# A change to a kernel

A Trainium2 kernel in raw Bass. Each change is traced through the code before it is run; then its result is given, and at the end why.

## The inputs

From the reference program:

~~~python
D_MODEL = 1024
BATCH = 1
SEQ = 512
DEPTH = 1
MEM_LEN = 256
N_MIXERS = 4
GROUP_WIDTH = D_MODEL // N_MIXERS
N_HEADS = 4
HEAD_DIM = GROUP_WIDTH // N_HEADS
GLA_KEY_DIM = HEAD_DIM // 2
GLA_LOWRANK = 16
GLA_GATE_NORM = 16.0
GDN_CONV = 4
CHUNK = 64
ROPE_BASE = 10000.0
XATTN_HEADS = 4
XATTN_HEAD_DIM = D_MODEL // XATTN_HEADS
D_FF = 2816
FFN_CONV = 3
EPS = 1e-6
IN_SPLITS = (
    GROUP_WIDTH, GROUP_WIDTH, GROUP_WIDTH, GROUP_WIDTH,
    GROUP_WIDTH, GROUP_WIDTH, GROUP_WIDTH, N_HEADS, N_HEADS, GROUP_WIDTH,
    N_HEADS * GLA_KEY_DIM, N_HEADS * GLA_KEY_DIM, GROUP_WIDTH, GLA_LOWRANK, GROUP_WIDTH,
    GROUP_WIDTH, GROUP_WIDTH, GROUP_WIDTH, GROUP_WIDTH,
)
IN_WIDTH = sum(IN_SPLITS)
DEPTH_2 = 2
RNN_WIDTH = 1024
RNN_BLOCKS = 16
RNN_CONV = 4
LRU_C = 8.0
NSA_HEADS = 16
NSA_KV_HEADS = 4
HEAD_DIM_2 = 64
GQA_REP = NSA_HEADS // NSA_KV_HEADS
CMP_BLOCK = 32
CMP_STRIDE = 16
CMP_HIDDEN = 128
SLC_BLOCK = 64
SLC_TOPK = 4
WINDOW = 256
Q_CHUNK = 64
SC_CONV = 3
def setup_inputs(seed=0):
    out = dict(first_inputs(seed))
    for name, value in second_inputs(seed + 1).items():
        if name != "x":
            out[name + "_2"] = value
    return out
def setup_inputs(seed=0):
    import zlib
    import numpy as np
    out = dict(_drawn_inputs(seed))
    spreads = {}
    factors = {'gdn_norm_w': 6.518,
     'gla_gk_bias': 8.0,
     'gla_norm_w': 6.05,
     'hgrn_norm_w': 5.979,
     'xattn_norm_w': 8.0,
     'mem_norm_w': 8.0,
     'norm_ffn_post_2': 3.081,
     'lru_b_r_2': 8.0,
     'lru_b_i_2': 7.516,
     'cmp_pe_k_2': 32.809,
     'cmp_pe_v_2': 8.0,
     'sc_conv_b_2': 6.023,
     'ffn_conv_b_2': 3.478,
     'ffn_norm_w': 8.0}
    for name, (base, spread) in spreads.items():
        noise = np.random.default_rng([zlib.crc32(name.encode()), seed]).standard_normal(out[name].shape)
        drawn = base * np.exp(spread * noise) if base else spread * noise
        out[name] = __import__('jax').numpy.asarray(drawn.astype(out[name].dtype))
    for name, factor in factors.items():
        out[name] = (out[name] * factor).astype(out[name].dtype)
    return out
~~~

## The kernel

This version passes the check below. Parts that the changes do not touch are left out, as marked.

~~~python
from contextlib import ExitStack
import numpy as np
import concourse.bass as bass
from concourse import mybir
ALU = mybir.AluOpType
ACT = mybir.ActivationFunctionType
F32 = mybir.dt.float32
F32R = mybir.dt.float32r
U32 = mybir.dt.uint32
I32 = mybir.dt.int32
AX_X = mybir.AxisListType.X
P = 128
T = 512
D = 1024
KT = D // P
MEM = 256
TT = T // P
FF = 2816
FT = FF // P
HEADS = 4
HD = 64
# ... lines 22 to 28 left out
RING = 6
HIGH = 3
SLOT_KT = 8
BANKS = 8
PRODUCT_BANKS = 4
# ... lines 34 to 49 left out
    at, where = 0, {}
# ... lines 51 to 112 left out
LEVELS = (1, 2, 4, 8, 16, 32, 64)
# ... lines 114 to 126 left out
        self.engine, self.semaphore, self.count = engine, semaphore, 0
# ... lines 128 to 131 left out
class Stage:
    def __init__(self, sync=None, tensor=None, scalar=None, vector=None, pool=None, **signals):
        self.sync, self.tensor, self.scalar, self.vector, self.pool = sync, tensor, scalar, vector, pool
        self.signals = signals
# ... lines 136 to 166 left out
        self.psum = ctx.enter_context(nc.psum_tensor("psum", [P, BANKS, T], F32))
# ... lines 168 to 175 left out
        self.tiles, self.first_tile = [], {}
# ... lines 177 to 199 left out
    def rounded(self, ap):
        tensor = ap.tensor
        if tensor.name not in self.aliases:
            self.aliases[tensor.name] = self.nc.alloc_sbuf_tensor_at(
                f"rounded_{tensor.name}", list(tensor.shape), F32R, offset=self.place[tensor.name])
        return bass.AP(tensor=self.aliases[tensor.name], offset=ap.offset, ap=ap.ap)
    def const(self, name):
        for table, where in self.tables:
            if name in where:
                a, b = where[name]
                return table[:, a:b]
    def vec(self, name):
        a, b = self.vec_at[name]
        return self.vecs[:, a:b]
    def chunks(self, name):
        return -(-PRODUCTS[name][1] // SLOT_KT)
    def load_weights(self, sp, first, last):
        for i in range(first, min(last, len(self.tiles))):
            name, j, k0, n = self.tiles[i]
            if i >= RING:
                sp.wait_ge(self.weights_used, i - RING + 1)
            sp.dma_start(self.ring[:, i % RING, 0:n, :], self.dram["w_" + name][j, :, k0:k0 + n, :]
                         ).then_inc(self.weights_landed[i % RING], 16)
    def load_ahead(self, sp, name):
        first = self.first_tile[name]
# ... lines 225 to 227 left out
    def split_weights(self, dve, name, j):
        self.split_until(dve, min(self.first_tile[name] + (j + 1) * self.chunks(name) + 2,
                   self.first_tile[{"mix_in": "mix_out", "ab_in": "ab_out"}[name]]
                   if name in ("mix_in", "ab_in") else len(self.tiles)))
    def split_until(self, dve, last):
        nc = self.nc
        for i in range(self.next_split, last):
            n = self.tiles[i][3]
            raw, high = self.ring[:, i % RING, 0:n, :], self.high[:, i % HIGH, 0:n, :]
            dve.wait_ge(self.weights_landed[i % RING], 16 * (i // RING + 1))
            if i >= HIGH:
                dve.wait_ge(self.weights_used, i - HIGH + 1)
            nc.vector.tensor_copy(self.rounded(high), raw).then_inc(self.weights_rounded, 1)
            dve.wait_ge(self.weights_rounded, i + 1)
            nc.vector.tensor_tensor(self.rounded(raw), raw, self.rounded(high), ALU.subtract).then_inc(self.weights_split, 1)
        self.next_split = max(last, self.next_split)
# ... lines 244 to 246 left out
        first, chunks = self.first_tile[name], self.chunks(name)
# ... lines 248 to 290 left out
def add_squares(k, pool, squared, added, width=T, tiles=KT):
# ... lines 292 to 303 left out
        self.summed, self.root, self.done = (k.sem(f"{name}_{s}") for s in ("summed", "root", "rstd"))
        self.bank, self.rstd = k.psum[:, BANKS - 1, 0:width], k.rstd[:, 0:width]
    def tensor(self):
        self.k.nc.tensor.matmul(self.bank, self.k.const("ones"), self.k.sum_sq[:, 0:self.width],
                                start=True, stop=True).then_inc(self.summed, 1)
    def vector(self, dve):
        dve.wait_ge(self.root, 1)
        self.k.nc.vector.reciprocal(self.rstd, self.rstd).then_inc(self.done, 1)
        dve.wait_ge(self.done, 1)
    def scalar(self, act):
        act.wait_ge(self.summed, 1)
        self.k.nc.scalar.activation(self.rstd, self.bank, ACT.Sqrt, bias=self.k.const("eps"), scale=1.0 / D
                                    ).then_inc(self.root, 1)
def load_root_table(k):
    k.nc.scalar.activation(k.roots[:, 0, 0:1], k.const("eps"), ACT.Sqrt)
def edge(k, name, before, first_gain, gain=None, shift=None, then=None, y=None):
    nc = k.nc
    squared, added, out = (before.signals[s] for s in ("squared", "added", "out"))
    summed, rooted, inverted, spread, renewed, resquared, counted, scaled, shifted, steps, done = (
        k.sem(f"{name}_{s}") for s in ("summed", "rooted", "inverted", "spread", "renewed", "resquared", "counted",
                                       "scaled", "shifted", "steps", "done"))
    SUMS, SPREAD = 4, 2
    ones = k.const("ones")
# ... lines 327 to 408 left out
    return Stage(tensor=tensor, scalar=scalar, vector=vector, renewed=renewed, done=done)
def double_edge(k, name, before, first_gain, gain, shift, then):
    nc = k.nc
    squared, added, squared_scaled, added_scaled, out = (before.signals[s] for s in (
        "squared", "added", "squared_scaled", "added_scaled", "out"))
    summed, rooted, inverted, spread, renewed, scaled, shifted, steps, done = (
        k.sem(f"{name}_{s}") for s in ("summed", "rooted", "inverted", "spread", "renewed", "scaled", "shifted",
                                       "steps", "done"))
    SUMS, SPREAD, SCALED = 4, 3, 0
    AHEAD = 3
    ones = k.const("ones")
# ... lines 420 to 427 left out
        last = (KT - 1) % 2
# ... lines 429 to 458 left out
    def vector(dve):
# ... lines 460 to 482 left out
        for j in range(KT + 1):
# ... lines 484 to 488 left out
            if j >= 1:
                dve.wait_ge(shifted, j)
                low = k.n_low[:, j - 1, :]
                nc.vector.scalar_tensor_tensor(k.rounded(low), low, shift[:, j - 1:j],
                                               k.rounded(k.n[:, j - 1, :]), ALU.add, ALU.subtract
                                               ).then_inc(done, 1)
    return Stage(tensor=tensor, scalar=scalar, vector=vector, renewed=renewed, done=done)
def keep_busy(k, pe, n):
    for _ in range(n):
        k.nc.tensor.matmul(k.psum[:, 1, 0:P], k.const("ident"), k.const("ones"), start=True, stop=True)
def memory_norm(k):
    nc = k.nc
    loaded, high, squared, added, done = (k.sem("mem_" + s) for s in ("loaded", "high", "squared", "added", "done"))
    gain = k.vec("mem_norm")
    squares = [k.scratch[:, 4 + i, 0:MEM] for i in range(2)]
    def sync(sp):
        sp.dma_start(k.mem, k.dram["mem_t"]).then_inc(loaded, 16)
    def scalar(act):
        act.wait_ge(loaded, 16)
        for j in range(KT):
            nc.scalar.activation(k.rounded(k.mem_high[:, j, :]), k.mem[:, j, :], ACT.Identity,
                                 scale=gain[:, j:j + 1]).then_inc(high, 1)
            if j >= 2:
                act.wait_ge(added, j - 1)
            nc.scalar.activation(squares[j % 2], k.mem[:, j, :], ACT.Square).then_inc(squared, 1)
    def pool(pool):
        for j in range(KT):
            pool.wait_ge(squared, j + 1)
            if j == 0:
                nc.gpsimd.tensor_copy(k.mem_sum, squares[0]).then_inc(added, 1)
# ... lines 519 to 532 stand in the diff
        k.sem("mem_" + s) for s in ("summed", "rooted", "inverted", "att_summed", "att_rooted", "att_inverted"))
    k_out, v_out = k.sem("mem_k_out"), k.sem("mem_v_out")
    bank = k.psum[:, BANKS - 1, :]
    def source(kk):
        return k.mem_high[:, kk, :], k.mem_low[:, kk, :]
# ... lines 538 to 540 left out
    def tensor(pe):
        pe.wait_ge(norm.signals["added"], KT)
        nc.tensor.matmul(bank[:, 0:MEM], k.const("ones"), k.mem_sum, start=True, stop=True).then_inc(summed, 1)
        pe.wait_ge(norm.signals["done"], KT)
        k.product(pe, "mem_k", source, MEM, k_out, banks_free=(before.signals["out"], KT))
        pe.wait_ge(before.signals["added"], KT)
        pe.wait_ge(rooted, 1)
        nc.tensor.matmul(bank, k.const("ones"), k.sum_sq[:], start=True, stop=True).then_inc(att_summed, 1)
        k.product(pe, "mem_v", source, MEM, v_out, banks_free=(k_out, KT))
    def scalar(act):
# ... lines 551 to 554 left out
        nc.scalar.activation(k.rstd, bank, ACT.Sqrt, bias=k.const("eps"), scale=1.0 / D).then_inc(att_rooted, 1)
    def vector(dve):
        k.split_weights(dve, "mem_k", -1)
        dve.wait_ge(rooted, 1)
        nc.vector.reciprocal(k.mem_rstd, k.mem_rstd).then_inc(inverted, 1)
        dve.wait_ge(inverted, 1)
        for name, dst, out in (("mem_k", k.mem_k, k_out), ("mem_v", k.mem_vt, v_out)):
            for j in range(KT):
                k.split_weights(dve, name, j)
                dve.wait_ge(k.weights_used, k.product_done(name, j))
                nc.vector.tensor_tensor(dst[:, j, :], k.psum[:, j % PRODUCT_BANKS, 0:MEM], k.mem_rstd, ALU.mult
                                        ).then_inc(out, 1)
                if name == "mem_v" and j == 1:
                    dve.wait_ge(att_rooted, 1)
                    nc.vector.reciprocal(k.rstd, k.rstd).then_inc(att_inverted, 1)
    return Stage(sync, tensor, scalar, vector, out=v_out, att_inverted=att_inverted)
# ... lines 571 to 589 left out
        k.product(pe, name, k.normed, T, out, between=turn_values, banks_free=(memory.signals["out"], KT))
# ... lines 591 to 594 left out
    def vector(dve):
        dve.wait_ge(memory.signals["att_inverted"], 1)
        for j in range(KT):
            k.split_weights(dve, name, j)
            dve.wait_ge(k.weights_used, k.product_done(name, j))
            nc.vector.tensor_tensor(k.z[:, j, :], k.psum[:, j % PRODUCT_BANKS, :], k.rstd, ALU.mult
                                    ).then_inc(out, 1)
    return Stage(sync, tensor, scalar, vector)
class Modulation:
    def __init__(self, k, name, first, n, per, tiles, cond, after=None):
        self.k, self.first, self.n, self.per, self.tiles, self.cond, self.after = k, first, n, per, tiles, cond, after
# ... lines 606 to 614 left out
        first, chunks = k.first_tile[name] + RING, k.chunks(name)
# ... lines 616 to 649 left out
def mixer_projection(k):
# ... lines 651 to 658 left out
    gain = k.vec("mix_norm")
# ... lines 660 to 682 left out
    with nc.Block() as block:
# ... lines 684 to 721 left out
                nc.tensor.matmul(root_bank, k.const("ones"), x_squares[j % HEADS], start=(j == 0),
                                 stop=(j == KT - 1)).then_inc(x_added, 1)
# ... lines 724 to 888 left out
        def _(dve):
# ... lines 890 to 953 left out
                    last = nc.vector.tensor_tensor_scan(k.cum[:, i, at], k.const("ones"), low[i][:, at], 0.0,
                                                        ALU.mult, ALU.add)
# ... lines 956 to 981 left out
            def grown_queries():
                dve.wait_ge(rows_risen, 4)
                dve.wait_ge(unit, 5)
                for m in range(2):
                    link(nc.vector.tensor_copy(
                        k.whole[:, m, :].unsqueeze(2),
                        k.qg[:, m, :].rearrange("p (c x) -> p c x", x=P)[:, :, P - 1:P]))
                    nc.vector.tensor_tensor(k.qg[:, m, :], k.qg[:, m, :], k.z[:, BQ + m, :], ALU.mult
                                            ).then_inc(masked, 1)
# ... lines 991 to 997 left out
            def low_part(j):
                dve.wait_ge(x_high, j + 1)
                nc.vector.scalar_tensor_tensor(k.rounded(k.n_low[:, j, :]), k.h[:, j, :], gain[:, j:j + 1],
                                               k.rounded(k.n[:, j, :]), ALU.mult, ALU.subtract
                                               ).then_inc(x_done, 1)
# ... lines 1003 to 1013 left out
            for j in range(n_out):
                k.split_weights(dve, name, j)
                dve.wait_ge(k.weights_used, k.product_done(name, j))
                bank = k.psum[:, j % PRODUCT_BANKS, :]
# ... lines 1018 to 1059 left out
def mixers(k):
# ... lines 1061 to 1065 left out
    picked, nb_used, q_kept, xs, x_new, xt_new = (
        k.sem("dx_" + s) for s in ("picked", "nb_used", "q_kept", "xs", "x_new", "xt_new"))
# ... lines 1068 to 1072 left out
    squared, summed, rooted, scaled, spread, valued, rounded, finished = (
        k.sem("hn_" + s) for s in ("squared", "summed", "rooted", "scaled", "spread", "valued", "rounded",
                                   "finished"))
    steps, asteps = k.sem("mx_steps"), k.sem("mx_asteps")
    D0, G0 = 0, 4
    z = k.z
    top = len(LEVELS) - 1
    D_STEPS = top * HEADS
# ... lines 1081 to 1084 left out
    DIAG, BIG, CROSS_A, CROSS_B, VALUES = -1, 5, 6, 7, 8
# ... lines 1086 to 1091 left out
    def blocks(a):
        return a.rearrange("p (c x) -> p c x", x=P)
    def tile_rows(hh, width):
        return slice(width * hh, width * hh + width)
# ... lines 1096 to 1102 stand in the diff
    SUM_BANK = (G0,) * 6 + (G0 + 2,) * 2
    SPREAD_BANK = (G0 + 1, G0, G0 + 1, G0, G0 + 1, G0, G0 + 3, G0 + 2)
    def norm_sums(pe, i):
        pe.wait_ge(squared, i + 1)
        if i in (4, 5):
# ... lines 1108 to 1116 stand in the diff
        n = 1 if i < 4 else i // 2
        pe.wait_ge(scaled, n)
        if i in (2, 3, 4):
            pe.wait_ge(valued, i - 1)
        for c in range(TT):
            for s in range(2):
                col = 8 * i + 2 * c + s
                last = nc.tensor.matmul(k.psum[head_rows(s), SPREAD_BANK[i], c * P:(c + 1) * P],
                                        k.rstd[:, col:col + 1].broadcast_to([P, HD]), k.const("ident"),
# ... lines 1126 to 1143 stand in the diff
            if x:
                pe.wait_ge(taken, x)
            for i in range(4):
                t, g = (RV, BV, CV, DI)[2 * x + i // 2], i % 2
                for q in range(4):
                    last = nc.tensor.transpose(
                        k.psum[:, G0 + i, q * P:(q + 1) * P],
                        z[:, t + q % 2, (2 * g + q // 2) * P:(2 * g + q // 2 + 1) * P], k.const("ident"))
            last.then_inc(filled, 1)
        def key_products(other):
            for m in range(2):
                if other == BQ:
                    pe.wait_ge(weighted, 2 * m + 2)
                for c in range(TT):
                    cols = slice(c * P, (c + 1) * P)
# ... lines 1159 to 1174 left out
        def ret_values(i):
            m, j = divmod(i, TT)
            pe.wait_ge(ret_weighted, 2 * i + 2)
            for s in range(2):
# ... lines 1179 to 1185 stand in the diff
            pe.wait_ge(picked, h + 1)
            pe.wait_ge(weighted, HEADS + h + 1)
            for c in range(TT):
                cols = slice(c * P, (c + 1) * P)
                last = nc.tensor.transpose(k.psum[:, D0 + h, cols], k.nb[h][:, cols], k.const("ident"))
            last.then_inc(nb_used, 1)
        def below(i):
# ... lines 1193 to 1197 left out
            for c in range(TT):
                cols = slice(c * P, (c + 1) * P)
                last = nc.tensor.matmul(k.psum[:, D0 + i % 2, cols], k.nb[h][:, cols], k.inv_n[:, h, cols],
                                        start=True, stop=True)
            last.then_inc(nb_used, 1)
        def update(i):
            n, h = divmod(i, HEADS)
            pe.wait_ge(q_kept, i - HEADS + 1)
            pe.wait_ge(xt_new, i)
            if n < top:
# ... lines 1208 to 1218 stand in the diff
            cum, tq, tk, width, heads = units[u]
# ... lines 1220 to 1226 left out
            for c in range(TT):
                for i in range(4):
                    cols = slice(c * P + 32 * i, c * P + 32 * i + 32)
# ... lines 1230 to 1234 left out
        def big(u):
# ... lines 1236 to 1240 left out
            for c in range(TT):
                for i in range(2):
                    at = c * P + HD * i
# ... lines 1244 to 1255 left out
        def cross(u, s):
# ... lines 1257 to 1270 left out
        def values(mixer):
            pe.wait_ge(merged, 4 if mixer == 2 else 12)
            for m in range(2):
                bank = G0 + m + (2 if mixer == 3 else 0)
                for j in range(TT):
# ... lines 1276 to 1282 left out
                    for s in range(2):
                        h = 2 * m + s
                        v = k.v_tok[:, mixer, j, h * HD:(h + 1) * HD]
                        at, n = ((0, 3 * P), (4 * P, 2 * P), (3 * P, P))[j]
# ... lines 1287 to 1289 left out
        def use(x):
            u, s = uses[x]
            pe.wait_ge(taken, TURNS + x)
            if s < BIG:
                small(u, s)
            elif s == BIG:
                big(u)
            elif s in (CROSS_A, CROSS_B):
                cross(u, s)
            else:
                values(2 if u == 0 else 3)
        def scan_keys(c):
            cols = slice(c * P, (c + 1) * P)
            pe.wait_ge(s_ready, c + 1)
            for h in range(HEADS):
                last = nc.tensor.matmul(k.psum[:, D0 + h % 2, (h // 2) * HD:(h // 2 + 1) * HD],
                                        z[head_rows(h), BK + h // 2, cols],
                                        k.state[head_rows(h), h // 2, :], start=True, stop=True)
            last.then_inc(ks, 1)
        def scan_solve(c):
# ... lines 1310 to 1316 stand in the diff
            cols = slice(c * P, (c + 1) * P)
            pe.wait_ge(u_ready, c + 1)
            if c < TT - 1:
                for h in range(HEADS):
                    at = 256 + (h // 2) * HD
                    last = nc.tensor.matmul(k.psum[head_rows(h), D0 + 1, at:at + HD],
# ... lines 1323 to 1351 left out
        for x in range(D_STEPS):
            if x + 1 < D_STEPS:
                below(HEADS + x + 1)
# ... lines 1355 to 1379 stand in the diff
        link = Link(act, asteps)
# ... lines 1381 to 1386 left out
        def beta_scale(h):
            act.wait_ge(weighted, h + 1)
            for c in range(TT):
                i = c * HEADS + h
                cols = slice(c * P, (c + 1) * P)
# ... lines 1392 to 1397 left out
        def q_keep(i):
            act.wait_ge(nb_used, i + 1)
            if i >= HEADS + 2:
                act.wait_ge(xs, i - HEADS - 1)
            nc.scalar.copy(k.q_sb[:, i % 2, :], k.psum[:, D0 + i % 2, :]).then_inc(q_kept, 1)
# ... lines 1403 to 1437 left out
        def cross_keep(u, s):
            heads = units[u][4]
            act.wait_ge(filled, use_at(u, s) + 1)
            at, n = (0, 4 * P) if s == CROSS_A else (4 * P, 2 * P)
# ... lines 1442 to 1444 left out
        def values_keep(u):
            act.wait_ge(filled, use_at(u, VALUES) + 1)
            mixer = 2 if u == 0 else 3
            bank = G0 if u == 0 else G0 + 2
            nc.scalar.copy(k.o[:, 2 * mixer:2 * mixer + 2, :], k.psum[:, bank:bank + 2, :]).then_inc(taken, 1)
        def after_use(x):
# ... lines 1451 to 1476 left out
        def high_part(i):
            act.wait_ge(valued, i + 1)
            j = MIX_ORDER[i]
            nc.scalar.copy(k.rounded(k.mix_high[j]), k.mix_low[j]).then_inc(rounded, 1)
# ... lines 1481 to 1488 left out
        for x in range(D_STEPS):
            if x + 1 < D_STEPS:
                q_keep(HEADS + x + 1)
            after_use(x)
        act.wait_ge(picked, HEADS * len(LEVELS))
# ... lines 1494 to 1496 left out
        after_use(D_STEPS)
        after_use(D_STEPS + 1)
# ... lines 1499 to 1525 stand in the diff
            if n >= 1:
                pool.wait_ge(nb_used, i - 3)
# ... lines 1528 to 1541 left out
        nc.gpsimd.memset(k.diag[:], 0.0).then_inc(cleared, 1)
# ... lines 1543 to 1559 left out
    def vector(dve):
        link = Link(dve, steps)
        def weight(kind, h):
# ... lines 1563 to 1567 left out
            else:
                nc.vector.tensor_tensor(k.ratio[:, h, :], k.psum[:, D0 + h, :], k.ratio[:, h, :], ALU.mult
                                        ).then_inc(weighted, 1)
        def ret_weight(i):
            m, j = divmod(i, TT)
            dve.wait_ge(ret_scored, i + 1)
# ... lines 1574 to 1580 stand in the diff
        def first_inverse(h):
            eye = k.const("ident").unsqueeze(1).broadcast_to([P, TT, P])
# ... lines 1583 to 1589 stand in the diff
            dve.wait_ge(xs, i - HEADS + 1)
            if n < top:
                dve.wait_ge(x_new, i - 3)
# ... lines 1593 to 1599 stand in the diff
            if t >= 2:
                dve.wait_ge(qs_ready, t - 1)
                dve.wait_ge(ks_ready, t - 1)
            b = LEVELS[n]
            g = units[u][0].rearrange("p (c x) -> p c x", x=2 * b)
            nc.vector.tensor_tensor(e[t % 2].rearrange("p (c x) -> p c x", x=2 * b), g,
                                    g[:, :, b - 1:b].broadcast_to([P, T // (2 * b), 2 * b]),
                                    ALU.subtract).then_inc(diffed, 1)
        def grown_queries(t):
            u = t // 7
            dve.wait_ge(decayed, t + 1)
            if t >= 2:
                dve.wait_ge(filled, level_use(t - 2) + 1)
            nc.vector.tensor_tensor(qs[t % 2], z[:, units[u][1], :], e[t % 2], ALU.mult).then_inc(qs_ready, 1)
        def take(u, s):
# ... lines 1615 to 1627 left out
        def cross_ends(u):
            if u:
                dve.wait_ge(filled, use_at(u - 1, CROSS_B) + 1)
            g = blocks(units[u][0])
# ... lines 1632 to 1642 stand in the diff
                                    ).then_inc(crossable, 1)
        def use(x):
            u, s = uses[x]
            if s == DIAG:
                grown_queries(7 * u)
                difference(7 * u + 1)
                take(u, s)
# ... lines 1650 to 1662 left out
        def scan_rest(c):
            v = k.v_tok[:, 1, c, :].rearrange("p (h d) -> p h d", d=HD)
            r4 = r.rearrange("p (h d) -> p h d", d=HD)
            if c == 0:
                nc.vector.tensor_copy(r4, v).then_inc(r_ready, 1)
                return
            dve.wait_ge(ks, c)
            link(nc.vector.tensor_tensor(
                r.rearrange("p (g o d) -> p o g d", g=2, o=2),
                k.psum[:, D0:D0 + 2, 0:2 * HD].rearrange("p o (g d) -> p o g d", g=2),
                k.gamma_tok[:, c * HEADS:(c + 1) * HEADS].rearrange("p (g o) -> p o g", g=2)
                .unsqueeze(3).broadcast_to([P, 2, 2, HD]), ALU.mult))
            nc.vector.tensor_tensor(r4, v, r4, ALU.subtract).then_inc(r_ready, 1)
        def scan_solved(c):
            dve.wait_ge(solved, c + 1)
            if c >= 1:
                dve.wait_ge(done_out, c)
            nc.vector.tensor_tensor(
                u_.rearrange("p (h d) -> p h d", d=HD),
                k.psum[:, D0, 256:512].rearrange("p (h d) -> p h d", d=HD),
                k.beta[:, c * HEADS:(c + 1) * HEADS].unsqueeze(2).broadcast_to([P, HEADS, HD]),
                ALU.mult).then_inc(u_ready, 1)
        def scan_state(c):
            dve.wait_ge(grown, c + 1)
            dve.wait_ge(done_out, c + 1)
            for m in range(2):
                step = nc.vector.scalar_tensor_tensor(
                    k.state[:, m, :], k.state[:, m, :], k.whole[:, m, c:c + 1],
                    k.psum[:, D0 + 1, 256 + m * HD:256 + (m + 1) * HD], ALU.mult, ALU.add)
                if m == 0:
                    link(step)
            step.then_inc(s_ready, 1)
# ... lines 1695 to 1698 left out
        def norm_scale(n):
            a, b = groups[n]
            dve.wait_ge(rooted, n + 1)
            nc.vector.reciprocal(k.rstd[:, 8 * a:8 * b], k.rstd[:, 8 * a:8 * b]).then_inc(scaled, 1)
        def norm_value(i):
            low = k.mix_low[MIX_ORDER[i]]
            dve.wait_ge(spread, i + 1)
            nc.vector.tensor_tensor(low, low, k.psum[:, SPREAD_BANK[i], :], ALU.mult).then_inc(valued, 1)
        def low_part(i):
            j = MIX_ORDER[i]
            dve.wait_ge(rounded, i + 1)
            nc.vector.tensor_tensor(k.rounded(k.mix_low[j]), k.mix_low[j], k.rounded(k.mix_high[j]),
                                    ALU.subtract).then_inc(finished, 1)
# ... lines 1712 to 1716 left out
        difference(0)
        for i in range(RETS):
            ret_weight(i)
            if i in (4, 6):
# ... lines 1721 to 1780 stand in the diff
    squared_scaled, added_scaled = (k.sem(f"{name}_{s}_scaled") for s in ("squared", "added"))
    def sync(sp):
        if mod is not None:
# ... lines 1784 to 1795 left out
    def scalar(act):
# ... lines 1797 to 1800 left out
        for j in range(KT):
            act.wait_ge(out, j + 1)
            if j >= 2:
                act.wait_ge(added, j - 1)
# ... lines 1805 to 1810 left out
    def pool(pool):
# ... lines 1812 to 1814 left out
        for j in range(KT - 1):
            for squares, total, ready, done in ((k.squares, k.sum_sq[:], squared, added),
                                                (k.scaled_squares, k.rstd, squared_scaled, added_scaled)):
                pool.wait_ge(ready, j + 1)
                if j == 0:
                    nc.gpsimd.tensor_copy(total, squares[:, 0, :]).then_inc(done, 1)
                else:
                    pool.wait_ge(done, j)
                    nc.gpsimd.tensor_tensor(total, total, squares[:, j % 2, :], ALU.add).then_inc(done, 1)
    def vector(dve):
        link = Link(dve, steps)
        k.split_weights(dve, name, -1)
        for j in range(KT):
# ... lines 1828 to 1835 left out
            if gain is not None:
                dve.wait_ge(out, j + 1)
# ... lines 1838 to 1843 stand in the diff
    nc = k.nc
# ... lines 1845 to 1848 left out
    with nc.Block() as block:
        @block.tensor
        def _(pe):
# ... lines 1852 to 1874 left out
        def _(dve):
# ... lines 1876 to 1889 left out
        def _(act):
# ... lines 1891 to 1907 left out
    mixed, moved, xsteps = k.sem("xa_mixed"), k.sem("xa_moved"), k.sem("xa_steps2")
    with nc.Block() as block:
        @block.tensor
        def _(pe):
# ... lines 1912 to 1919 left out
        def _(act):
# ... lines 1921 to 1929 left out
def ffn_up(k, idx, before=None):
    nc = k.nc
    name = f"up_{idx}"
    both = idx == 0
# ... lines 1934 to 2022 left out
    return Stage(sync, tensor, scalar, vector, out=out, n_out=2 * FT, hid_done=hid_done)
def plain_product(k, name, rhs, y, mod=None, before=None):
    nc = k.nc
    out, squared, added = (k.sem(f"{name}_{s}") for s in ("out", "squared", "added"))
# ... lines 2027 to 2049 left out
        add_squares(k, pool, squared, added, tiles=KT - 1)
    def vector(dve):
        for j in range(-1, KT):
            k.split_weights(dve, name, j)
            if mod is not None and j >= 0:
                mod.sums(dve, j)
        if mod is not None:
            mod.finish(dve)
    return Stage(sync, tensor, scalar, vector, pool, squared=squared, added=added, out=out)
# ... lines 2059 to 2062 left out
def ab_front(k, before):
# ... lines 2064 to 2095 left out
    ROT_BANK = (4, 5, 6, 7, 4, 5, 6, 7, 4, 5, 6, 7)
# ... lines 2097 to 2121 left out
            nc.tensor.matmul(k.psum[:, (6, 4)[kind], 0:1], pe_sums[:, kind, :], k.const("ones")[:, 0:1],
                             start=True, stop=True).then_inc(hid, 1)
# ... lines 2124 to 2156 left out
                                           k.z[:, tile + i % 2, at:at + P], k.const("ident"))
# ... lines 2158 to 2243 left out
        k.product(pe, name, k.normed, T, out, between=between, inputs_ready=before.signals["done"],
                  lead=3)
# ... lines 2246 to 2315 left out
        def high_part(i):
            act.wait_ge(multiplied, i + 1)
            nc.scalar.copy(k.rounded(k.z[:, XR + i, :]), lru_t[i]).then_inc(halved, 1)
# ... lines 2319 to 2440 left out
            link(nc.vector.tensor_tensor(t3, t3, k.const("earlier").unsqueeze(1).broadcast_to([P, NG, 64]),
                                         ALU.mult))
# ... lines 2443 to 2477 left out
        def low_part(i):
            dve.wait_ge(halved, i + 1)
            link(nc.vector.tensor_tensor(k.rounded(k.z[:, GR + i, :]), lru_t[i], k.rounded(k.z[:, XR + i, :]),
                                         ALU.subtract))
# ... lines 2482 to 2559 left out
    scored, biased, maxed, risen, normed, turned, kept, mixed, moved, steps = (
        k.sem("sa_" + s) for s in ("scored", "biased", "maxed", "risen", "normed", "turned", "kept",
                                   "mixed", "moved", "steps"))
# ... lines 2563 to 2567 left out
        first = 0 if b == 0 else max(0, i - 2)
# ... lines 2569 to 2715 left out
    out, padded, steps, done, hid_done = (k.sem("sc_" + s) for s in ("out", "padded", "steps", "done", "hid_done"))
# ... lines 2717 to 2755 left out
    return Stage(sync, tensor, scalar, vector, out=out, n_out=3 * KT, hid_done=hid_done)
# ... lines 2757 to 2763 left out
def build(nc, dram, wheres, vec_at):
    with ExitStack() as ctx:
# ... lines 2766 to 2771 left out
        k.high = k.sb("high", [P, HIGH, SLOT_KT, P])
# ... lines 2773 to 2783 left out
        with ExitStack() as first:
            k.tables.append((k.sb("consts_1", [P, dram["consts_1"].shape[1]], ctx=first), wheres[1]))
            k.masks = k.sb("masks", [P, len(LEVELS), P], ctx=first)
            with ExitStack() as a:
                k.z = k.sb("z1", [P, 31, T], ctx=a)
                upper = k.sb("upper", [P, 12, T], ctx=a)
                with ExitStack() as b:
# ... lines 2791 to 2802 left out
                    k.next_stages()
# ... lines 2804 to 2816 stand in the diff
                    k.nb = [k.z[:, BV, :], k.z[:, BV + 1, :], k.n[:, 2, :], k.n[:, 3, :]]
                    k.mix_low = [k.z[:, t + i, :] for t in (RG, BG, CG, DG) for i in range(2)]
                    k.mix_high = [k.z[:, t, :] for t in (DF, DF + 1, RQ, RQ + 1, CQ, CK, DQ, DQ + 1)]
                    k.mix_gain = [1.0, 1.0] + [k.vec(s) for s in ("gdn_norm", "gla_norm", "hgrn_norm")
                                               for _ in range(2)]
                    delta = mixers(k)
                def memory_rows(tiles):
                    return tiles.rearrange("p a (b x) -> p (a b) x", x=MEM)
                k.mem, k.mem_high, k.mem_low = (memory_rows(upper[:, 4 * i:4 * i + 4, :]) for i in range(3))
                k.mem_rstd, k.mem_sum = (k.scratch[:, 2 + i, 0:MEM] for i in range(2))
                k.mem_k, k.mem_vt = memory_rows(k.z[:, 0:4, :]), memory_rows(k.z[:, 24:28, :])
# ... lines 2828 to 2834 stand in the diff
                together(k, delta, norm, mixed, memory, queries(k, memory, mixed))
                k.next_stages()
                cross_attention(k)
                together(k, Stage(pool=k.clear_previous), residual_product(k, "att_o", lambda kk: (k.att_high[:, kk, :], k.att_low[:, kk, :]),
                                             k.vec("ffn_norm")))
# ... lines 2840 to 2851 left out
        at = dram["consts_2"].shape[1]
# ... lines 2853 to 2861 left out
        norm = double_edge(k, "ab_norm", down, k.vec("final_norm"), mod_part(k, 0, 1), mod_part(k, 0, 0), "ab_in")
        together(k, Stage(pool=k.clear_previous), up, down, norm, ab_front(k, norm))
        idle = k.high[:, :, :, :].rearrange("p a b x -> p (a b x)")
# ... lines 2865 to 2873 left out
        mixed = plain_product(k, "ab_out", lambda kk: (
# ... lines 2875 to 2889 left out
        together(k, Stage(pool=k.clear_previous), mixed, norm_1, up_1, down_1, norm_2, short, short_out, norm_3, up_2, down_2, norm_4,
                 store_output(k, norm_4))
# ... lines 2892 to 2904 left out
def tiled(w):
    kk, n = w.shape
# ... lines 2907 to 2922 left out
    for i, (table, _) in enumerate(tables):
# ... lines 2924 to 2993 left out
    at, vec_at = 0, {}
# ... lines 2995 to 3000 left out
def program(nc, arrays, wheres, vec_at):
    dram = {name: nc.dram_tensor("in_" + name, v.shape, mybir.dt.from_np(v.dtype), kind="ExternalInput").ap()
            for name, v in arrays.items()}
    dram["out"] = nc.dram_tensor("out_t", (P, KT, T), F32, kind="ExternalOutput").ap()
# ... lines 3005 to 3014 left out
~~~

## The check

Each version is built for the chip and then run in the instruction-level simulator with its race detector on. The run must end, and the outputs must be finite and agree with the reference within bounds. A version can fail by a data race, a semaphore race, a deadlock, NaN or inf, wrong values, a read of memory that it has not written, or a refusal by the build. The simulator fills memory that was never written with NaN and refuses most reads of bytes that still belong to an earlier tile.

## Change 1, to the kernel above

~~~diff
--- before.py
+++ after.py
@@ -519,14 +519,11 @@
             else:
                 pool.wait_ge(added, j)
                 nc.gpsimd.tensor_tensor(k.mem_sum, k.mem_sum, squares[j % 2], ALU.add).then_inc(added, 1)
-    def vector(dve):
-        k.split_weights(dve, "mix_out", -1)
-        for j in range(KT):
-            dve.wait_ge(high, j + 1)
-            nc.vector.scalar_tensor_tensor(k.rounded(k.mem_low[:, j, :]), k.mem[:, j, :], gain[:, j:j + 1],
-                                           k.rounded(k.mem_high[:, j, :]), ALU.mult, ALU.subtract
-                                           ).then_inc(done, 1)
-    return Stage(sync=sync, scalar=scalar, vector=vector, pool=pool, added=added, done=done)
+    def low_part(dve, j):
+        dve.wait_ge(high, j + 1)
+        nc.vector.scalar_tensor_tensor(k.rounded(k.mem_low[:, j, :]), k.mem[:, j, :], gain[:, j:j + 1],
+                                       k.rounded(k.mem_high[:, j, :]), ALU.mult, ALU.subtract).then_inc(done, 1)
+    return Stage(sync=sync, scalar=scalar, pool=pool, added=added, done=done, low_part=low_part)
 def memory_projections(k, norm, before):
     nc = k.nc
     summed, rooted, inverted, att_summed, att_rooted, att_inverted = (
@@ -1096,7 +1093,7 @@
     e = [k.scratch[:, i, :] for i in range(2)]
     qs = [k.scratch[:, 2 + i, :] for i in range(2)]
     kk_s = [k.scratch[:, 4 + i, :] for i in range(2)]
-    fwd, bwd, late = k.cross[:, 0, :], k.cross[:, 1, :], k.cross[:, 2, 0:3 * P]
+    fwd, bwd, late = k.cross[0], k.cross[1], k.cross[2][:, 0:3 * P]
     r, u_ = k.sum_sq[:, 0:256], k.sum_sq[:, 256:512]
     groups = ((0, 4), (4, 6), (6, 8))
     square_rooms = k.nt + [k.scratch[:, i, :] for i in range(4)]
@@ -1108,9 +1105,10 @@
             pe.wait_ge(valued, 4)
         if i in (6, 7):
             pe.wait_ge(taken, TURNS + len(uses))
-        pair = k.const("head_ones")[:, 0:P:HD]
+        pair = k.const("head_ones")[:, HD - 1:P]
         for c in range(TT):
-            last = nc.tensor.matmul(k.psum[:, SUM_BANK[i], 8 * i + 2 * c:8 * i + 2 * c + 2],
+            at = 8 * i + 2 * c
+            last = nc.tensor.matmul(k.psum[:, SUM_BANK[i], at:at + HD + 1],
                                     square_rooms[i][:, c * P:(c + 1) * P], pair, start=True, stop=True)
         last.then_inc(summed, 1)
     def norm_spread(pe, i):
@@ -1126,18 +1124,15 @@
                                         start=True, stop=True)
         last.then_inc(spread, 1)
     def last_norms(pe, kk):
-        if kk == 0:
-            for i in (6, 7):
-                norm_sums(pe, i)
-        if kk == 2:
+        if kk == 1:
             for i in (6, 7):
                 norm_spread(pe, i)
     def sync(sp):
         first = k.first_tile["mix_out"]
-        sp.wait_ge(nb_used, HEADS * len(LEVELS))
-        k.load_weights(sp, first, first + 1)
+        sp.wait_ge(xs, HEADS * top)
+        k.load_weights(sp, first, first + 2)
         sp.wait_ge(filled, use_at(2, VALUES) + 1)
-        k.load_weights(sp, first + 1, first + RING)
+        k.load_weights(sp, first + 2, first + RING)
         sp.wait_ge(done_out, TT)
     def tensor(pe):
         def turn(x):
@@ -1179,7 +1174,7 @@
                 h = 2 * m + s
                 last = nc.tensor.matmul(k.psum[head_rows(s), G0 + 2 + m, j * P:T],
                                         k.v_tok[:, 0, j, h * HD:(h + 1) * HD],
-                                        k.ret_w[:, 2 * (i % 2) + s, 0:T - j * P],
+                                        k.ret_w[2 * (i % 2) + s][:, 0:T - j * P],
                                         start=(j == 0), stop=(j == TT - 1))
             last.then_inc(ret_mixed, 1)
         def first_inverse(h):
@@ -1208,11 +1203,11 @@
                 pe.wait_ge(x_new, i)
                 for c in range(TT):
                     cols = slice(c * P, (c + 1) * P)
-                    nc.tensor.matmul(k.psum[:, D0 + 2, cols], k.inv_t[:, h, cols], k.q_sb[:, i % 2, cols],
+                    nc.tensor.matmul(k.psum[:, D0 + 2, cols], k.inv_t[h][:, cols], k.q_sb[:, i % 2, cols],
                                      start=True, stop=True)
             for c in range(TT):
                 cols = slice(c * P, (c + 1) * P)
-                last = nc.tensor.matmul(k.psum[:, D0 + 3, cols], k.q_sb[:, i % 2, cols], k.inv_t[:, h, cols],
+                last = nc.tensor.matmul(k.psum[:, D0 + 3, cols], k.q_sb[:, i % 2, cols], k.inv_t[h][:, cols],
                                         start=True, stop=True)
             last.then_inc(xs, 1)
         def small(u, s):
@@ -1310,7 +1305,7 @@
             cols = slice(c * P, (c + 1) * P)
             pe.wait_ge(r_ready, c + 1)
             for h in range(HEADS):
-                last = nc.tensor.matmul(k.psum[:, D0, 256 + h * HD:256 + (h + 1) * HD], k.inv_t[:, h, cols],
+                last = nc.tensor.matmul(k.psum[:, D0, 256 + h * HD:256 + (h + 1) * HD], k.inv_t[h][:, cols],
                                         r[:, h * HD:(h + 1) * HD], start=True, stop=True)
             last.then_inc(solved, 1)
         def scan_out(c):
@@ -1355,25 +1350,45 @@
             update(HEADS + x)
             use(x)
         pe.wait_ge(xt_new, HEADS * len(LEVELS))
-        for c in range(TT):
-            if c >= 1:
-                scan_keys(c)
-                use(D_STEPS + c)
-            if c >= 2:
-                norm_spread(pe, 2 * c - 3)
-            scan_solve(c)
-            if c == 0:
-                use(D_STEPS)
-                for i in range(4):
-                    norm_sums(pe, i)
-            elif c == 1:
-                norm_spread(pe, 0)
-            elif c == 2:
-                norm_spread(pe, 2)
-            scan_out(c)
-        use(D_STEPS + TT)
+        def busy(n, bank=D0 + 3):
+            for _ in range(n):
+                nc.tensor.matmul(k.psum[:, bank, 3 * P:T], k.const("ident"), k.const("ones"), start=True, stop=True)
+        scan_solve(0)
+        busy(3)
+        scan_out(0)
+        busy(4)
+        scan_keys(1)
+        use(D_STEPS)
+        scan_solve(1)
+        norm_sums(pe, 0)
+        scan_out(1)
+        norm_sums(pe, 1)
+        scan_keys(2)
+        busy(6)
+        use(D_STEPS + 1)
+        scan_solve(2)
+        norm_sums(pe, 2)
+        scan_out(2)
+        norm_sums(pe, 3)
+        scan_keys(3)
+        use(D_STEPS + 2)
+        scan_solve(3)
+        busy(3)
+        scan_out(3)
+        norm_spread(pe, 0)
+        use(D_STEPS + 3)
+        norm_spread(pe, 1)
+        busy(3, D0 + 1)
+        norm_spread(pe, 2)
+        busy(3, D0 + 1)
+        norm_spread(pe, 3)
+        use(D_STEPS + 4)
         for i in (4, 5):
             norm_sums(pe, i)
+        busy(8, D0 + 1)
+        for i in (6, 7):
+            norm_sums(pe, i)
+        busy(4, D0 + 1)
         for i in (4, 5):
             norm_spread(pe, i)
     def scalar(act):
@@ -1499,27 +1514,23 @@
         norm_root(0)
         act.wait_ge(ks_ready, 21)
         after_use(D_STEPS + 2)
-        high_part(0)
-        after_use(D_STEPS + 3)
-        high_part(1)
-        high_part(2)
         act.wait_ge(done_out, TT)
         for m in range(2):
             nc.scalar.copy(k.o[:, 2 + m, :], k.psum[:, D0 + 2 + m, :]).then_inc(delta_kept, 1)
+        after_use(D_STEPS + 3)
         act.wait_ge(delta_kept, 2)
         for i in (4, 5):
             square(i)
+        for i in range(4):
+            high_part(i)
         after_use(D_STEPS + 4)
         act.wait_ge(taken, TURNS + len(uses))
         for i in (6, 7):
             square(i)
-        high_part(3)
         norm_root(1)
-        high_part(4)
-        high_part(5)
         norm_root(2)
-        high_part(6)
-        high_part(7)
+        for i in range(4, KT):
+            high_part(i)
     def pool(pool):
         def pick(i):
             n, h = divmod(i, HEADS)
@@ -1574,7 +1585,7 @@
             if i >= 2:
                 dve.wait_ge(ret_mixed, i - 1)
             for s in range(2):
-                nc.vector.tensor_tensor(k.ret_w[:, 2 * (i % 2) + s, 0:T - j * P],
+                nc.vector.tensor_tensor(k.ret_w[2 * (i % 2) + s][:, 0:T - j * P],
                                         k.psum[:, G0 + s, 0:T - j * P],
                                         k.const(f"decay{2 * m + s}")[:, 0:T - j * P], ALU.mult
                                         ).then_inc(ret_weighted, 1)
@@ -1583,7 +1594,7 @@
             dve.wait_ge(nb_used, h + 1)
             nc.vector.tensor_tensor(blocks(k.inv_n[:, h, :]), eye, blocks(k.psum[:, D0 + h, :]), ALU.subtract
                                     ).then_inc(x_new, 1)
-            nc.vector.tensor_tensor(blocks(k.inv_t[:, h, :]), eye, blocks(k.nb[h]), ALU.subtract
+            nc.vector.tensor_tensor(blocks(k.inv_t[h]), eye, blocks(k.nb[h]), ALU.subtract
                                     ).then_inc(xt_new, 1)
         def update(i):
             n, h = divmod(i, HEADS)
@@ -1593,7 +1604,7 @@
                 nc.vector.tensor_tensor(k.inv_n[:, h, :], k.inv_n[:, h, :], k.psum[:, D0 + 2, :],
                                         ALU.subtract).then_inc(x_new, 1)
             dve.wait_ge(xt_new, i - 3)
-            nc.vector.tensor_tensor(k.inv_t[:, h, :], k.inv_t[:, h, :], k.psum[:, D0 + 3, :],
+            nc.vector.tensor_tensor(k.inv_t[h], k.inv_t[h], k.psum[:, D0 + 3, :],
                                     ALU.subtract).then_inc(xt_new, 1)
         def difference(t):
             u, n = divmod(t, 7)
@@ -1632,11 +1643,15 @@
             nc.vector.tensor_tensor(blocks(bwd), g[:, :, P - 1:P].broadcast_to([P, TT, P]), g, ALU.subtract
                                     ).then_inc(ends, 1)
         def cross_scale(u):
+            cross_multiply(u)
+            cross_part(u)
+        def cross_multiply(u):
             cum, tq, tk, width, heads = units[u]
             dve.wait_ge(factors, 2 * u + 2)
             link(nc.vector.tensor_copy(k.mark[:, 2:4], fwd[:, 2 * P - 1:T - 1:P]))
             link(nc.vector.tensor_tensor(fwd, fwd, z[:, tq, :], ALU.mult))
             link(nc.vector.tensor_tensor(bwd, bwd, z[:, tk, :], ALU.mult))
+        def cross_part(u):
             link(nc.vector.tensor_copy(late[:, 0:P], fwd[:, 2 * P:3 * P]))
             link(nc.vector.tensor_scalar(late[:, P:2 * P], fwd[:, 3 * P:T], k.mark[:, 3:4], None, ALU.mult))
             nc.vector.tensor_scalar(late[:, 2 * P:3 * P], bwd[:, 0:P], k.mark[:, 2:3], None, ALU.mult
@@ -1721,60 +1736,66 @@
                 first_inverse(i // 2 - 2)
         first_inverse(2)
         first_inverse(3)
-        for x in range(D_STEPS):
+        for x in range(D_STEPS - 1):
             update(HEADS + x)
             use(x)
         scan_rest(0)
-        use(D_STEPS)
+        update(HEADS + D_STEPS - 1)
+        grown_queries(18)
         scan_solved(0)
+        difference(19)
+        scan_state(0)
+        take(2, 3)
+        scan_rest(1)
+        cross_multiply(2)
+        grown_queries(19)
+        scan_solved(1)
+        difference(20)
+        take(2, 4)
+        scan_state(1)
+        scan_rest(2)
+        cross_part(2)
+        grown_queries(20)
         dve.wait_ge(ret_kept, 2)
         gate(0)
-        scan_state(0)
-        scan_rest(1)
-        use(D_STEPS + 1)
         gate(1)
-        scan_solved(1)
+        scan_solved(2)
+        scan_state(2)
+        scan_rest(3)
         norm_scale(0)
         dve.wait_ge(taken, TURNS + uses.index((0, VALUES)) + 1)
         gate(2)
-        scan_state(1)
-        scan_rest(2)
-        use(D_STEPS + 2)
-        norm_value(0)
-        scan_solved(2)
+        scan_solved(3)
         gate(3)
-        norm_value(1)
-        scan_state(2)
-        scan_rest(3)
-        use(D_STEPS + 3)
-        norm_value(2)
-        scan_solved(3)
+        for i in range(2):
+            norm_value(i)
         k.split_until(dve, k.first_tile["mix_out"] + 1)
+        for i in range(2, 4):
+            norm_value(i)
+        k.split_until(dve, k.first_tile["mix_out"] + 2)
         low_part(0)
-        norm_value(3)
         low_part(1)
         low_part(2)
         dve.wait_ge(delta_kept, 2)
         for i in (4, 5):
             gate(i)
-        norm_scale(1)
         low_part(3)
         dve.wait_ge(taken, TURNS + len(uses))
         for i in (6, 7):
             gate(i)
-        for i in (4, 5):
-            norm_value(i)
-        k.split_until(dve, k.first_tile["mix_out"] + 2)
+        norm_scale(1)
+        norm_value(4)
+        norm_scale(2)
+        norm_value(5)
         for i in (4, 5):
             low_part(i)
-        norm_scale(2)
         for i in (6, 7):
             norm_value(i)
         for i in (6, 7):
             low_part(i)
     return Stage(sync, tensor, scalar, vector, pool, finished=finished, last_norms=last_norms)
 def residual_product(k, name, rhs, gain=None, mod=None, before=None, next_gain=None,
-                     mixed=None):
+                     mixed=None, memory=None):
     nc = k.nc
     out, squared, added, steps, done = (k.sem(f"{name}_{s}") for s in ("out", "squared", "added", "steps",
                                                                        "done"))
@@ -1838,6 +1859,8 @@
                 link(nc.vector.tensor_scalar(k.n_low[:, j, :], k.h[:, j, :], gain[:, j:j + 1], None,
                                              ALU.mult))
                 split(k, link, k.n[:, j, :], k.n_low[:, j, :]).then_inc(done, 1)
+            if memory is not None:
+                memory.signals["low_part"](dve, j)
     return Stage(sync, tensor, scalar, vector, pool, squared=squared, added=added, out=out, done=done,
                  squared_scaled=squared_scaled, added_scaled=added_scaled)
 def cross_attention(k):
@@ -2804,13 +2827,13 @@
                     k.o = k.n
                     k.v_tok = k.n_low[:, :, :].rearrange("p (m a) (b x) -> p m (a b) x", m=4, x=256)
                     idle = k.ring[:, :, :, :].rearrange("p a b x -> p (a b x)")
-                    k.inv_n = idle[:, 0:HEADS * T].rearrange("p (h x) -> p h x", h=HEADS)
-                    k.diag = idle[:, HEADS * T:2 * HEADS * T].rearrange("p (h c x) -> p h c x", h=HEADS, c=TT)
-                    k.ret_w = idle[:, 2 * HEADS * T:3 * HEADS * T].rearrange("p (h x) -> p h x", h=HEADS)
+                    k.inv_n = idle[:, 2 * T:6 * T].rearrange("p (h x) -> p h x", h=HEADS)
+                    k.diag = idle[:, 6 * T:10 * T].rearrange("p (h c x) -> p h c x", h=HEADS, c=TT)
+                    k.ret_w = [idle[:, t * T:(t + 1) * T] for t in (0, 1, 10, 11)]
                     k.cross = k.ret_w
                     idle = k.high[:, :, :, :].rearrange("p a b x -> p (a b x)")
-                    k.inv_t = idle[:, 0:HEADS * T].rearrange("p (h x) -> p h x", h=HEADS)
-                    k.q_sb = idle[:, HEADS * T:HEADS * T + 2 * T].rearrange("p (h x) -> p h x", h=2)
+                    k.inv_t = [idle[:, t * T:(t + 1) * T] for t in (0, 1, 4, 5)]
+                    k.q_sb = idle[:, 2 * T:4 * T].rearrange("p (h x) -> p h x", h=2)
                     k.off = k.z[:, RQ:RQ + 6, :].rearrange("p a x -> p (a x)").rearrange("p (h x) -> p h x", h=HEADS)
                     k.comp = k.z[:, MISC, :]
                     k.nt = [k.z[:, t, :] for t in (CV, CV + 1, DI, DI + 1)]
@@ -2828,7 +2851,7 @@
                 k.mem_v = k.z[:, 4:8, :].rearrange("p (m a) x -> p m (a x)", m=2)
                 mix_rhs = lambda kk: (k.mix_high[MIX_ORDER[kk]], k.mix_low[MIX_ORDER[kk]])
                 norm = memory_norm(k)
-                mixed = residual_product(k, "mix_out", mix_rhs, k.vec("att_norm"), mixed=delta)
+                mixed = residual_product(k, "mix_out", mix_rhs, k.vec("att_norm"), mixed=delta, memory=norm)
                 memory = memory_projections(k, norm, mixed)
                 k.att_high, k.probs_t = k.z[:, 16:24, :], upper[:, 0:8, :]
                 k.z = k.att_low = k.z[:, 8:16, :]
~~~

### Trace

1. Hunks in order.
 - `memory_norm`: DVE stage removed, its body becomes `low_part(dve, j)`, passed through the signals.
 - `fwd, bwd, late` become list items; `norm_sums` writes 65 columns instead of 2.
 - `last_norms`: sums 6 and 7 leave it, and the spreads move to kk 1.
 - `sync`: gate is `xs` 24 instead of `nb_used` 28, for two tiles instead of one.
 - `ret_w`, `inv_t`: lists.
 - PE tail re-ordered, with `busy` matmuls into `D0 + 3` and `D0 + 1`.
 - ACT tail: `after_use(D_STEPS + 3)` and high parts 0, 1, 2, 4 and 5 move later, high part 3 earlier.
 - DVE: `cross_scale` split in two; tail re-ordered; use 23 opened up.
 - `residual_product` gets `memory`; ring and high layouts are permuted.

2. Removed memory DVE stage. It held `split_weights("mix_out", -1)`, the waits on `high`, and `done`. Code that stays makes that split as well: `residual_product.vector` begins with `k.split_weights(dve, name, -1)`. `low_part` is called once for each j of 0..7, so `done` reaches 8, as `pe.wait_ge(norm.signals["done"], KT)` needs. PE reaches that wait after the mix_out product. DVE trip 7 needs only mix_out matmuls, and `high` comes from ACT's memory stage, whose waits are on `loaded` and Pool's `added`. No cycle appears. `mem_low` is written later than before and first read after `done` 8.

3. `norm_sums`. Is the 65-wide output right? `head_ones[:, 63:128]` has 65 columns, matching `at:at+65`. The old columns 0 and 64 stood for heads 0 and 1; with block ones, column 63 equals column 0 and 64..127 all equal head 1. Column `at` gets head 0, `at+1` head 1, and `at+2..at+64` gets spill. For i=0, c=0 the range is 0..64; c=1 starts at 2 and overwrites the spill; i=3, c=3 is 30..94; i=5 ends at 110; i=7, c=3 is 62..126. Starts ascend within a bank, so no finished pair is touched. Each matmul is a closed start/stop group.

4. Does the spill meet a reader in bank G0? The root of group 0 reads columns 0..31, and sums 4 are held by `pe.wait_ge(valued, 4)`, after the reads of spreads 1 and 3. Sums 6 and 7 go to `G0 + 2`, after `taken` reaches `TURNS + len(uses)`. Spread 7 overwrites that bank only after `scaled` 3, which follows the root read. Spread 5 overwrites G0 after `scaled` 2. Closed.

5. Ring layout. The ring is 6 x 1024 = 12 tiles of T, so slot s holds tiles 2s and 2s+1. Now `ret_w`/`cross` take slots 0 and 5, `inv_n` slots 1 and 2, `diag` slots 3 and 4. No tile is shared. If mix_in has 31 column tiles of one chunk and comes first, mix_out starts at tile 31: 31 % 6 = 1. That count is not printed, but the old layout, which freed slots 0 and 1 early and loaded one tile, agrees. Tiles 31 and 32 enter slots 1 and 2 = `inv_n`.

6. Is `inv_n` dead at `xs` 24? `xs` gains one per `update(i)`, i = 4..27, so 24 means update 27 has finished. `inv_n` is last read in `below(27)`, issued on PE before update 27; the Trainium skill says MATMULs start and complete in program order. DVE writes `inv_n` only for `n < top`, last at i = 23. The remaining slots 3, 4, 5, 0 load after `filled` reaches `use_at(2, VALUES) + 1`, past every use of `diag` and `cross`.

7. High layout: 3 slots of 2 tiles. `inv_t` takes slots 0 and 2, `q_sb` slot 1. Tile 31 splits into 31 % 3 = 1, `q_sb`, last read in update 27. Tile 32 goes to slot 2, `inv_t[2..3]`, last read by `scan_solve(3)`. DVE calls both splits after `scan_solved(3)`, which waits `solved` 4. Both are safe.

8. `busy` in `D0 + 3`, columns 384..511. The first call follows `xt_new` 28, so DVE's reads of that bank are over. The last is before `scan_out(3)`, whose `done_out` 4 gates ACT's copy. A start clears the bits of the whole bank on the quadrants it writes; `scan_out`'s matmul lines into that bank are left out, though calls sit between complete `scan_out` calls. The `D0 + 1` calls come after `scan_out(3)`: `scan_rest(3)` read the bank before `scan_solve(3)` and `scan_state(2)` before `scan_keys(3)`. No other engine is reading either bank.

9. Deadlock, the scan loop. Chunk 0: `scan_rest(0)` and `update(27)` come first; PE use 23 needs `grown_queries(17)`, earlier on DVE. PE `scan_solve(0)` leads to `scan_solved(0)`, then `scan_out(0)`, then `scan_state(0)`. `take(2, 3)` lets use 24 past `taken`. `scan_rest(1)` needs `ks` 1, issued before use 24; use 24 needs `grown_queries(18)`, which precedes `cross_multiply(2)` and its `factors` 6. ACT's lines raising `factors` are left out; printed lines show no dependence on use 24.

10. Middle and end. `scan_keys(2)` needs `scan_state(1)`, fed by `scan_out(1)`; `norm_sums(0)` and `(1)` wait on squares whose calls are not printed. Use 25 needs `grown_queries(20)`, after `scan_rest(2)` with `ks` 2, issued earlier. Use 26 needs `cross_part(2)`, also earlier on DVE. `norm_scale(0)` needs `rooted` 1, after sums 3 and `after_use(25)`. PE spread 0 precedes use 27; ACT's `after_use(27)` follows `done_out` 4, already issued. No circle.

11. Last norms. ACT's `high_part(3)` waits `valued` 4; spreads 0..3 precede use 28 on PE and need nothing from ACT after `norm_root(0)`. Use 28 follows `after_use(27)`. Squares 6 and 7 follow use 28 and lead to sums 6 and 7, roots 1 and 2, scale 1, spread 4, value 4, scale 2, spread 5, value 5. Low parts 4 and 5 finish before DVE waits for spreads 6 and 7. PE issues these at kk 1, whose operands are finished before.

12. Scratch reuse. Squares 4..7 use scratch 0..3. `e` was last read for `grown_queries(20)` and `ks_ready` 21: ACT waits the latter, and `after_use(25)` follows use 25, which needs the former. `mem_sum` overwrites scratch 3 only after ACT's memory squares, behind `norm_root(2)`, hence behind sums 7.

13. Split of `cross_scale`. `k.mark`, `fwd` and `bwd` are produced under `link` in `cross_multiply` and read later on the same queue in `cross_part`; the last write alone signals the PE. The former `use(23)` through `use(27)` bodies are partly unseen, so completeness of the opened list (`cross_ends` included) rests on unseen lines.

14. Weighing. No printed line yields a fault. The riskiest access is the early load of two weight tiles over `inv_n`, closed by `sp.wait_ge(xs, HEADS * top)`. What remains open is the unseen order of `factors`. The forecast is a pass.

Verdict before the run: it passes the check (chance of passing: 75 in 100).

### Result

The version passed the check. It also gave the right result on a Trainium2 chip.

## Why change 1 passed

A near version failed with a data race:

~~~text
PsumBankConflict: PSUM bank conflict (core 0): DVE READ(psum) and the earlier PE WRITE(psum) both use PSUM bank 1, partitions 0-31, and nothing orders them: the earlier instruction is PE instruction #2097 and engine DVE is only synchronized with PE instructions through #2093.
Prior Instruction I-3232 :  PE Matmult out=[dt.float32@psum_set+896:[[4096, 128], [1, 128]]] in=[dt.float32@consts_0_set+128:[[385, 128], [1, 128]], dt.float32@consts_0_set:[[385, 128], [1, 128]]] start_tensor_calc=True stop_tensor_calc=True tile_size=(128, 128) tile_position=(0, 0) 
[cut]
~~~

From that version to this one:

~~~diff
--- before.py
+++ after.py
@@ -1351,7 +1351,7 @@
             use(x)
         pe.wait_ge(xt_new, HEADS * len(LEVELS))
-        def busy(n):
+        def busy(n, bank=D0 + 3):
             for _ in range(n):
-                nc.tensor.matmul(k.psum[:, D0 + 1, 3 * P:T], k.const("ident"), k.const("ones"), start=True, stop=True)
+                nc.tensor.matmul(k.psum[:, bank, 3 * P:T], k.const("ident"), k.const("ones"), start=True, stop=True)
         scan_solve(0)
         busy(3)
@@ -1379,15 +1379,15 @@
         use(D_STEPS + 3)
         norm_spread(pe, 1)
-        busy(3)
+        busy(3, D0 + 1)
         norm_spread(pe, 2)
-        busy(3)
+        busy(3, D0 + 1)
         norm_spread(pe, 3)
         use(D_STEPS + 4)
         for i in (4, 5):
             norm_sums(pe, i)
-        busy(8)
+        busy(8, D0 + 1)
         for i in (6, 7):
             norm_sums(pe, i)
-        busy(4)
+        busy(4, D0 + 1)
         for i in (4, 5):
             norm_spread(pe, i)
~~~

The added `busy` matmuls are the likeliest place to break: nothing waits on them, so whatever bank they write must have no reader on another engine that is not ordered before or after them. In the scan they now take the default `bank=D0 + 3`. DVE's last read of that bank is in its final `update`, and PE passes `pe.wait_ge(xt_new, HEADS * len(LEVELS))` (28) first. ACT copies the bank only after `act.wait_ge(done_out, TT)`, and the last such call stands before `scan_out(3)`.

The near version sent every call to `D0 + 1`. Its message names a PE write at element 896 = 512 + 384: bank 1, columns 384 to 511. DVE is ordered through PE #2093 and the write is #2097. Four instructions fit `busy(4)` after `scan_out(0)`, so the reader is likely `scan_state(0)`. That reads columns 256 to 383 of `D0 + 1` after `done_out`, while `busy(4)` runs. The columns are disjoint, but by the Trainium skill's PSUM page two engines may not access one bank and quadrant at once.

The later calls keep `D0 + 1` safely. `scan_solve(3)` waits for `r_ready` 4, raised by `scan_rest(3)`, which DVE issues after `scan_state(2)`, the last DVE readers of that bank.

The trace in hindsight. Step 8 decided it: it checked both banks against DVE's reads and `D0 + 3` against ACT's copy, and gave the waits that order the reads of `D0 + 3`. One clause of step 11 is too strong: it says that spreads 0..3 need nothing from ACT after `norm_root(0)`, but spreads 1..3 stand behind `use(D_STEPS + 3)` on PE, whose wait on `taken` needs use 26 to be taken; DVE's tail has no `take` for it, so this falls to ACT's `after_use(D_STEPS + 2)`, which comes after `norm_root(0)`. That call precedes `high_part(3)` on ACT, so the step's conclusion holds. Step 14 ranked the early weight load over `inv_n` as riskiest; the near version points to the `busy` bank instead, a matter of ranking. Step 5's count of 31 mix_in tiles was an assumption. Step 8 on `scan_out`'s start flags, step 9 on the lines raising `factors`, step 10 on the square calls and step 13 on the opened `use` bodies rested on left-out lines. The passing run settles these doubts for this program: no deadlock, race or wrong value came of them.

To carry over. When filler matmuls with no semaphore are added, check for each call that no other engine can be reading any column of the target PSUM bank at that point, and name the wait on PE that orders the last reader before it.
